# A change to a kernel

A Trainium2 kernel in raw Bass. Each change is traced through the code before it is run; then its result is given, and at the end why.

## The inputs

From the reference program:

~~~python
D_MODEL = 1024
BATCH = 1
SEQ = 1024
DEPTH = 2
CTX_LEN = 256
GRID_W = 64
D_BRANCH = D_MODEL // 2
N_EVEN = (DEPTH + 1) // 2
N_ODD = DEPTH // 2
POOL_WINDOWS = (2, 4, 8, 16)
POOL_GROUP = D_BRANCH // len(POOL_WINDOWS)
SHORT_CONV_W = 3
RWKV_HEAD = 64
RWKV_HEADS = D_BRANCH // RWKV_HEAD
D_DECAY_LORA = 32
D_AAA_LORA = 32
D_GATE_LORA = 96
CONF_CONV_W = 31
EVEN_IN = 6 * D_BRANCH
ODD_IN = 8 * D_BRANCH
NORM_EPS = 1e-6
LNX_EPS = 64e-5
CONF_LN_EPS = 1e-5
_first_inputs = first_inputs
_narrow_inputs = first_inputs
DEPTH_2 = 1
N_ATT_HEADS = 8
ATT_HEAD_DIM = 64
ATT_WIDTH = N_ATT_HEADS * ATT_HEAD_DIM
KV_LATENT = 128
IDX_HEADS = 4
IDX_DIM = 64
TOPK_MAX = 256
Q_BLOCK = 128
N_MLP_GROUPS = 8
MLP_GROUP_DIM = 64
MLP_WIDTH = N_MLP_GROUPS * MLP_GROUP_DIM
CHUNK = 128
MIX_WIDTH = ATT_WIDTH + MLP_WIDTH
D_FF = 2816
DEEPNORM_ALPHA = float((2 * DEPTH_2) ** 0.25)
DEEPNORM_BETA = float((8 * DEPTH_2) ** -0.25)
LN_EPS = 1e-5
_first_inputs_2 = second_inputs
def setup_inputs(seed=0):
    out = dict(first_inputs(seed))
    for name, value in second_inputs(seed + 1).items():
        if name != "x":
            out[name + "_2"] = value
    return out
def setup_inputs(seed=0):
    import zlib
    import numpy as np
    out = dict(_drawn_inputs(seed))
    spreads = {}
    factors = {'kv_norm_g_2': 2.745}
    for name, (base, spread) in spreads.items():
        noise = np.random.default_rng([zlib.crc32(name.encode()), seed]).standard_normal(out[name].shape)
        drawn = base * np.exp(spread * noise) if base else spread * noise
        out[name] = __import__('jax').numpy.asarray(drawn.astype(out[name].dtype))
    for name, factor in factors.items():
        out[name] = (out[name] * factor).astype(out[name].dtype)
    return out
~~~

## The kernel

This version passes the check below. Parts that the changes do not touch are left out, as marked.

~~~python
from contextlib import ExitStack, contextmanager
import itertools
import concourse.bass as bass
import numpy as np
from concourse import mybir
P = 128
D = 1024
KD = D // P
SEQ = 1024
CTX = 256
T = SEQ + CTX
DB = 512
JB = DB // P
# ... lines 14 to 27 left out
HALF = 64
# ... lines 29 to 42 left out
        self.base = 0
class Link:
    def __init__(self, eng, sem):
        self.eng, self.sem, self.loop, self.here = eng, sem, 0, 0
    def __call__(self, ins):
        self.here += 1
        ins.then_inc(self.sem.h, 1)
# ... lines 50 to 63 left out
def program(nc, A):
# ... lines 65 to 78 left out
    with root:
        def sb(ctx, name, shape):
            return ctx.enter_context(nc.sbuf_tensor(name, shape, fp32))
        def sem(name):
            return Sem(nc, root, name)
        PS = root.enter_context(nc.psum_tensor("PS", [P, 8 * 512], fp32))
        def bank(b, n=512, at=0):
            return PS[:, b * 512 + at:b * 512 + at + n]
        xT = sb(root, "xT", [P, KD, T])
        vec = sb(root, "vec", [P, NV])
        ident = sb(root, "ident", [P, P])
# ... lines 90 to 109 left out
        o_ready = sem("o_ready")
# ... lines 111 to 173 left out
        with ExitStack() as ctx:
# ... lines 175 to 181 left out
            with nc.Block("setup") as block:
                @block.sync
                def _(sp):
# ... lines 185 to 189 left out
                    sp.dma_start(ident[:, :], A["ident"]).then_inc(consts_in.h, 16)
# ... lines 191 to 237 left out
        class Parts:
            def __init__(self, ctx, name, kt, width):
                self.high = ctx.enter_context(nc.sbuf_tensor(f"{name}_high", [P, kt, width], fp32r))
                self.low = ctx.enter_context(nc.sbuf_tensor(f"{name}_low", [P, kt, width], fp32r))
# ... lines 242 to 245 left out
        class Weights:
            def __init__(self, ctx, name, kt):
                self.raw = sb(ctx, f"{name}_raw", [P, 2, kt, P])
                self.high = ctx.enter_context(nc.sbuf_tensor(f"{name}_wh", [P, 2, kt, P], fp32r))
                self.low = ctx.enter_context(nc.sbuf_tensor(f"{name}_wl", [P, 2, kt, P], fp32r))
            def load(self, sp, n, s, src, kt=None):
                sp.wait_ge(w_low[s].h, w_low[s].base + n)
                sp.dma_start(self.raw[:, s, 0:kt], src).then_inc(w_loaded[s].h, 16)
# ... lines 254 to 282 left out
        class Cut:
# ... lines 284 to 299 left out
            def on_act(self, act):
                for c, (t, w) in enumerate(self.chunks):
                    self.await_chunk(act, c)
                    for k in range(self.kt):
                        high_part(self.parts.high[:, k, t:t + w], self.src[:, k, t:t + w]).then_inc(high_ready.h, 1)
# ... lines 305 to 325 left out
        class Norm(Cut):
# ... lines 327 to 405 left out
            def on_act(self, act):
                for c, (t, w) in enumerate(self.chunks):
                    if self.centre and c in self.late():
                        self.root(act, c)
                    for k in range(KD):
                        act.wait_ge(scaled.h, self.at(scaled) + self.count(c, k))
                        high = self.parts.high[:, k, t:t + w]
                        if self.bias is None:
                            ins = high_part(high, self.t(c, k))
                        else:
                            ins = nc.scalar.activation(high, self.t(c, k), ACT.Identity, bias=self.bias(k, c))
                        ins.then_inc(high_ready.h, 1)
# ... lines 418 to 425 left out
            def on_dve(self, dve):
                for c, (t, w) in enumerate(self.chunks):
# ... lines 428 to 430 left out
                    for k in range(KD):
                        dve.wait_ge(high_ready.h, high_ready.base + self.count(c, k))
                        low, high = self.parts.low[:, k, t:t + w], self.parts.high[:, k, t:t + w]
                        if self.bias is None:
                            ins = low_part(low, self.t(c, k), high)
                        else:
                            ins = nc.vector.scalar_tensor_tensor(low, self.t(c, k), self.bias(k, c), high.bitcast(fp32),
                                                                 ALU.add, ALU.subtract)
                        ins.then_inc(parts_ready.h, 1)
# ... lines 440 to 558 left out
        def deepnorm_update(m, t, w, at, alpha=ALPHA):
            x = xT[:, m, t:t + w]
            return nc.vector.scalar_tensor_tensor(x, x, alpha, PS[:, at:at + w], ALU.mult, ALU.add)
        def in_e_stage(parts, head):
# ... lines 563 to 565 left out
            PW = (SEQ // LINE) * LW + CTX + 16
# ... lines 567 to 587 left out
            with ExitStack() as ctx:
# ... lines 589 to 601 left out
                with nc.Block("in_e") as block:
# ... lines 603 to 666 left out
                    def _(act):
                        def finish(m):
# ... lines 669 to 676 left out
                            elif q == VB:
                                if i:
                                    act.wait_ge(yb_stored.h, yb_stored.base + 16 * i)
                                nc.scalar.activation(yb, psum(m), ACT.Copy).then_inc(evacuated[s].h, 1)
# ... lines 681 to 699 left out
                    def _(dve):
# ... lines 701 to 710 left out
                        def finish(m):
                            i, q = tiles[m]
                            s = m % 2
                            done = evacuated[s].h, evacuated[s].base + m // 2 + 1
                            if q in (U, GC, GB):
                                dve.wait_ge(tile_done[s].h, tile_done[s].base + m // 2 + 1)
                            if q == U:
# ... lines 718 to 721 left out
                                nc.vector.tensor_copy(*tail).then_inc(done[0], 1)
                                dve.wait_ge(*done)
# ... lines 724 to 726 left out
                                src, n, width = pad, 1, PW
                                while n < window:
# ... lines 729 to 731 left out
                                    src, n = win, 2 * n
# ... lines 733 to 742 left out
                            elif q == GC:
# ... lines 744 to 748 left out
                                nc.vector.tensor_tensor(*tail, ALU.mult).then_inc(done[0], 1)
                                dve.wait_ge(*done)
# ... lines 751 to 757 left out
                            elif q == GB:
                                pool_rows(i, 2)
                                nc.vector.tensor_tensor(yb, yb, psum(m), ALU.mult).then_inc(done[0], 1)
                                dve.wait_ge(*done)
                            elif q == ZB:
                                dve.wait_ge(*done)
                                nc.vector.tensor_tensor(yb, yb, sz[:, :], ALU.mult).then_inc(yb_ready.h, 1)
                        def matvec(r):
                            dve.wait_ge(rest_in[r % 2].h, rest_in[r % 2].base + 16 * (r // 2 + 1))
                            for w in range(1 if r >= 24 else 2):
                                ins = nc.vector.tensor_tensor_reduce(
                                    out=junk, in0=slots[:, r % 2], in1=cs[:, w], scale=1.0, scalar=0.0, op0=ALU.mult,
                                    op1=ALU.add, accum_out=rest[:, r, w:w + 1])
                                if w == 0 and r < 24:
                                    link(ins)
                            ins.then_inc(rest_done.h, 1)
# ... lines 774 to 810 left out
        def mix_stage():
# ... lines 812 to 814 left out
            with ExitStack() as ctx:
# ... lines 816 to 850 left out
                with nc.Block("mix") as block:
# ... lines 852 to 871 left out
                    def mixed_to(q, n):
                        at, arr, mus, j = tiles[q]
                        return um[:, n, j, :] if arr is None else zout[:, (q - JB) % ZOUT, :]
                    @block.scalar
                    def _(act):
                        def rest(q):
# ... lines 878 to 887 left out
                            for n, mu in enumerate(mus):
                                nc.scalar.activation(mixed_to(q, n), zin[:, s, 1:PAD_T + 1], ACT.Copy,
# ... lines 890 to 914 left out
                        for n, (lo, hi, f) in enumerate(((0, 64, ACT.Tanh), (64, P, ACT.Copy))):
                            act.wait_ge(M["low_done"], 3)
                            nc.scalar.activation(hid[lo:hi, :], PS[lo:hi, 0:PAD_T], f).then_inc(M["hid_ready"], 1)
# ... lines 918 to 1000 left out
                    def _(pe):
                        pe.wait_ge(loaded.h, loaded.base + 96)
                        for j in range(JB):
                            pe.wait_ge(M["mixed"], 3 * j + 3)
                            for c, (t, w) in enumerate(PAD_CHUNKS):
                                for n in range(2):
                                    lo = 64 * n
                                    nc.tensor.matmul(PS[lo:lo + 64, t:t + w], low1[:, j, lo:lo + 64],
# ... lines 1009 to 1056 left out
        def scan_stage():
            NC = P // HALF
# ... lines 1059 to 1067 left out
            T_V, T_A, T_B, T_K = range(4)
            halves = [slice(0, HALF), slice(HALF, P)]
            with ExitStack() as ctx:
                tin = sb(ctx, "scan_tin", [P, 12, JB, P])
                AR = sb(ctx, "AR", [P, 2, 2, JB, NC, 2, HALF])
                Bc = sb(ctx, "Bc", [P, JB, NC, 2, HALF])
                Kc = sb(ctx, "Kc", [P, JB, NC, 2, HALF])
                Vc = sb(ctx, "Vc", [P, JB, NC, 2, HALF])
# ... lines 1076 to 1082 stand in the diff
                LMK = sb(ctx, "LMK", [P, NC, 2 * JB, P])
                X0 = sb(ctx, "X0", [P, NC, 2 * JB, HALF])
                XT0 = sb(ctx, "XT0", [P, NC, 2 * JB, HALF])
                X = sb(ctx, "X", [P, NC, 2 * JB, HALF])
                XT = sb(ctx, "XT", [P, NC, 2 * JB, HALF])
                TT = sb(ctx, "TT", [P, NC, 2 * JB, HALF])
# ... lines 1089 to 1091 left out
                WT = sb(ctx, "WT", [P, NC, 2, JB, HALF])
                ST = sb(ctx, "ST", [P, 2, JB, HALF])
                osb = sb(ctx, "osb", [P, 2, JB, P])
                reset = sb(ctx, "reset", [P, JB, P])
                masks = sb(ctx, "masks", [P, M_LEVELS + 2 * (LEVELS - 1), HALF])
                names = ("cum_ready", "exp_ready", "prepared", "v_ready", "transposed", "tok_ready", "products", "masked",
                         "t_done", "t_ready", "x_done", "x_ready", "xt_done", "xt_ready", "akv_done", "akv_ready",
                         "wt_done", "wt_ready", "uv_done", "uv_ready", "sa_done", "sa_ready", "r_done", "u_done", "st_ready",
                         "o_done")
# ... lines 1101 to 1106 left out
                def tokens(c, d):
                    return halves[own_half(c, d)]
# ... lines 1109 to 1115 left out
                with nc.Block("scan") as block:
                    @block.sync
                    def _(sp):
# ... lines 1119 to 1121 left out
                        to = tin[:, :].rearrange("p f j t -> p (f j) t")
                        def load_turn(fwd, bwd):
                            for lo, hi, at, t in ((0, 6, 0, fwd), (6, 10, 0, bwd), (10, 12, 6, bwd)):
                                sp.dma_start(to[:, lo * JB:hi * JB, :],
                                             flat_in[:, at * JB:(at + hi - lo) * JB, t:t + P])\
# ... lines 1127 to 1134 left out
                    def _(dve):
                        link = Link(dve, dve_step)
                        link(nc.vector.memset(ST[:, :, :, :], 0.0))
# ... lines 1138 to 1147 left out
                        def prepare(g, p):
# ... lines 1149 to 1177 left out
                            for d in range(2):
                                f = lambda q: tin[:, 6 * d + q]
                                part = Kc[:, :].rearrange("p j c d t -> p (j c d t)")[:, d * 512:d * 512 + 512]\
# ... lines 1181 to 1186 left out
                            for d in range(2):
                                dve.wait_ge(S["exp_ready"], g * 2 + (d + 1))
                                for c in ((slice(0, NC),), (1, 0))[d]:
                                    q = c if d == 0 else 1 - c
                                    f = lambda x: x.rearrange("p j (q t) -> p j q t", q=NC)[:, :, q]
                                    nc.vector.tensor_tensor(Kc[:, :, c, d], f(tin[:, 6 * d + k_]), f(cum[:, d]),
                                                            ALU.mult)
                                    nc.vector.tensor_tensor(Bc[:, :, c, d], f(tin[:, 6 * d + aa]), f(cum[:, d]),
                                                            ALU.mult)
                                    yield
                                    nc.vector.scalar_tensor_tensor(AR[:, p, 0, :, c, d], f(tin[:, 6 * d + kk]), -1.0,
                                                                   f(E1[:, d]), ALU.mult, ALU.mult)
                                    last = nc.vector.tensor_tensor(AR[:, p, 1, :, c, d], f(tin[:, 6 * d + r]),
                                                                   f(cex[:, d]), ALU.mult)
                                last.then_inc(S["prepared"], 1)
# ... lines 1202 to 1204 left out
                        def body(g, p, out):
# ... lines 1206 to 1210 left out
                            def decayed(dst, c, b):
                                dst = dst[:, c].rearrange("p u (q t) -> p (u q) t", q=2)
                                src = PS[:, b * 512:(b + 2) * 512].rearrange("p (u t) -> p u t", t=HALF)
                                for q, m in ((0, M_STRICT), (1, M_INCL)):
                                    ins = nc.vector.copy_predicated(
                                        dst[:, q::2], masks[:, m].unsqueeze(1).to_broadcast([P, 2 * JB, HALF])
                                        .bitcast(mybir.dt.int32), src[:, q::2])
                                return ins
                            def pairs_turned(c, b):
                                src = PS[:, b * 512:(b + 2) * 512].rearrange("p (u t) -> p u t", t=HALF)
                                return nc.vector.copy_predicated(
                                    XT0[:, c], masks[:, M_PAIR_T].unsqueeze(1).to_broadcast([P, 2 * JB, HALF])
                                    .bitcast(mybir.dt.int32), src[:, 0::2])
                            def pairs(h):
                                dst = X0[:, :].rearrange("p c (h j) t -> p c h j t", h=2)[:, :, h]
                                src = bank(2 + h).rearrange("p (c j t) -> p c j t", c=NC, j=JB)
                                m = masks[:, M_PAIR].unsqueeze(1).unsqueeze(1).to_broadcast([P, NC, JB, HALF])
                                return nc.vector.copy_predicated(dst, m.bitcast(mybir.dt.int32), src)
# ... lines 1229 to 1237 left out
                            for lv in range(1, LEVELS + 1):
                                for c in range(NC):
                                    dve.wait_ge(S["t_done"], g * T_DONE + (2 + 2 * c if lv == 1 else
                                                                           4 + 8 * (lv - 2) + 4 * c + 4))
                                    if lv == 1:
                                        m = masks[:, M_QUAD].unsqueeze(1).to_broadcast([P, 2 * JB, HALF])
                                        ins = nc.vector.tensor_tensor(
                                            TT[:, c], bank(2 + 2 * c).rearrange("p (u t) -> p u t", t=HALF), m,
                                            ALU.mult)
                                    else:
# ... lines 1248 to 1250 left out
                                        ins = nc.vector.tensor_tensor(
                                            TT[:, c].rearrange("p (h j) t -> p h j t", h=2),
                                            by_head(two_banks(2 + 2 * c, 256)), m, ALU.mult)
                                    ins.then_inc(S["t_ready"], 1)
# ... lines 1255 to 1261 left out
                            for c in range(NC):
# ... lines 1263 to 1271 left out
                                st = ST[:, :, :, :]
# ... lines 1273 to 1276 left out
                                nc.vector.tensor_tensor(st, st, factor.unsqueeze(3).to_broadcast([P, 2, JB, HALF]),
                                                        ALU.mult).then_inc(S["st_ready"], 1)
# ... lines 1279 to 1281 left out
                    def _(act):
                        link = Link(act, act_step)
                        def exponentials(g, p, d):
                            act.wait_ge(S["cum_ready"], g * 2 + (d + 1))
                            link(nc.scalar.activation(E1[:, d], cex[:, d], ACT.Exp, scale=-EXP_HALF))
                            yield
                            link(nc.scalar.activation(cex[:, d], cum[:, d], ACT.Exp, scale=-EXP_HALF))
                            yield
                            nc.scalar.activation(cum[:, d], cum[:, d], ACT.Exp, scale=EXP_HALF)
# ... lines 1291 to 1299 stand in the diff
                            def move(dst, src, done, n, ready):
# ... lines 1301 to 1311 stand in the diff
                                    xt_n = g * XT_DONE + (8 * (lv - 1) + 4 * c + 4)
                                    if lv == 1:
                                        move(flat(X, c), bank(2 + 2 * c), "x_done", g * X_DONE + (2 + 2 * c), "x_ready")
                                        act.wait_ge(S["xt_done"], xt_n)
                                        nc.scalar.activation(by_head(XT)[:, 0], bank(6 + c, 256), ACT.Copy)
                                        nc.scalar.activation(by_head(XT)[:, 1], bank(3 + 2 * c, 256), ACT.Copy)\
                                            .then_inc(S["xt_ready"], 1)
                                    elif lv < LEVELS:
                                        move(by_head(X), two_banks(2 + 2 * c, 256), "x_done",
                                             g * X_DONE + (4 + 8 * (lv - 2) + 4 * c + 4), "x_ready")
                                        move(flat(XT, c), bank(6 + c), "xt_done", xt_n, "xt_ready")
                                    else:
                                        move(by_head(XT), two_banks(2 + 2 * c, 256), "xt_done", xt_n, "xt_ready")
                                    if lv == 2:
                                        move(flat(AKV, c), bank(c), "akv_done", g * (2 * NC) + (2 * c + 2), "akv_ready")
                                    if lv in (3, 4):
                                        for _ in range(2):
                                            next(exps[lv - 3], None)
                                for e in exps[0:max(lv - 2, 0)]:
                                    for _ in e:
                                        pass
                            for c in range(NC):
# ... lines 1334 to 1349 stand in the diff
                                t = out * P if d == 0 else out * -P + (SEQ - P)
                                act.dma_start(scan_out[d][:, :, t:t + P], osb[:, d]).then_inc(scan_stored.h, 16)
                        all_turns(body)
                        link.end()
                        act.wait_ge(scan_stored.h, scan_stored.base + 32 * MAIN_TURNS)
                    @block.gpsimd
                    def _(pool):
                        def join_values(g):
                            pool.wait_ge(scan_in_sem.h, g * LOADS + (scan_in_sem.base + LOADS))
                            for d in range(2):
                                for c in range(NC):
                                    nc.gpsimd.tensor_copy(Vc[:, :, c, d], tin[:, 6 * d + 2, :, tokens(c, d)])\
                                        .then_inc(S["v_ready"], 1)
                        join_values(0)
                        def body(g, p, out):
                            if g != LAST:
                                join_values(g + 1)
# ... lines 1367 to 1391 stand in the diff
                                    ins = nc.tensor.matmul(bank(b + h, P, j * P)[dp], src[hp, j, c, d],
                                                           AR[hp, p, :, j, c, d], start=True, stop=True)
                                    if j == JB - 1:
                                        ins.then_inc(S[done], 1)
                            def lower_products():
                                for c in range(NC):
                                    for j, h, d in units:
                                        hp, dp = halves[h], halves[d]
                                        ins = nc.tensor.matmul(bank(2 + h, HALF, (c * JB + j) * HALF)[dp],
                                                               AR[hp, p, 0, j, c, d], Bc[hp, j, c, d], start=True,
                                                               stop=True)
                                        if c == NC - 1 and j == JB - 1:
                                            ins.then_inc(S["products"], 1)
                            def within(b, lhsT, rhs_, done):
                                for j, h, d in units:
                                    u, dp = unit_at(j, h), halves[d]
                                    ins = nc.tensor.matmul(bank(b, HALF, u * HALF)[dp], lhsT[dp, u], rhs_(dp, u, j, h),
                                                           start=True, stop=True)
                                    if j == JB - 1 and h == 1:
                                        ins.then_inc(S[done], 1)
                            def spread(place, src, lhsT, rhs_, done):
                                for j, h, d in units:
                                    u, at = unit_at(j, h), halves[src(h, d)]
                                    b, n, to = place(h, d)
                                    ins = nc.tensor.matmul(bank(b, HALF, (n + j) * HALF)[halves[to]], lhsT[at, u],
                                                           rhs_[at, u], start=True, stop=True)
                                    if j == JB - 1:
                                        ins.then_inc(S[done], 1)
                            same = lambda h, d: d
                            crossed = lambda h, d: d ^ h
                            def t_products(lv, c):
                                if lv == 1:
                                    pe.wait_ge(S["masked"], g * BANKS_FREED + (2 + c))
                                    within(2 + 2 * c, LMB[:, c, :, 0:HALF], lambda dp, u, j, h: X0[dp, c, u], "t_done")
# ... lines 1426 to 1430 left out
                            def x_products(lv, c):
                                if lv == 1:
                                    pe.wait_ge(S["masked"], g * BANKS_FREED + 3)
                                    if c == 0:
                                        pe.wait_ge(S["tok_ready"], g * 8 + 8)
# ... lines 1436 to 1438 left out
                                if lv == 1:
                                    within(2 + 2 * c, XT0[:, c], lambda dp, u, j, h: TT[dp, c, u], "x_done")
                                    spread(lambda h, d: ((6 + c, 3 + 2 * c)[h], 0, d ^ h), same, TT[:, c], XT0[:, c],
                                           "xt_done")
                                elif lv < LEVELS:
                                    spread(lambda h, d: (2 + 2 * c + h, 0, d), crossed, XT[:, c], TT[:, c], "x_done")
# ... lines 1445 to 1455 stand in the diff
                            decayed_products(0, Kc, 0, "products")
                            t_products(1, 1)
                            x_products(1, 0)
                            pe.wait_ge(S["masked"], g * BANKS_FREED + 4)
                            decayed_products(1, Kc, 0, "products")
                            x_products(1, 1)
                            for lv in range(2, LEVELS + 1):
                                for c in range(NC):
                                    t_products(lv, c)
                                if lv == 2:
                                    for c in range(NC):
# ... lines 1467 to 1492 stand in the diff
                                    if not first_turn:
                                        pe.wait_ge(S["st_ready"], g * NC)
                                else:
                                    pe.wait_ge(S["st_ready"], g * NC + c)
                                for j, h, d in units:
                                    hp, dp = halves[h], halves[d]
                                    ins = nc.tensor.matmul(bank(h, HALF, j * HALF)[dp], WT[hp, c, d, j], ST[hp, d, j],
                                                           start=True, stop=True)
                                    if j == JB - 1:
                                        ins.then_inc(S["sa_done"], 1)
# ... lines 1503 to 1529 stand in the diff
            stored[0].base += 32 * MAIN_TURNS
            o_ready.base += 4 * MAIN_TURNS
        def rwkv_out_stage(yT):
            OF, OB, R, K, V, A0, A1, G, Z = range(9)
            ZC_AT = 16
            with ExitStack() as ctx:
# ... lines 1536 to 1543 left out
                with nc.Block("rwkv_out") as block:
                    @block.sync
                    def _(sp):
                        sp.dma_start(head_ones[:, :], A["head_ones"]).then_inc(heads_in_place.h, 16)
                        for j in range(JB):
# ... lines 1549 to 1557 left out
                            for n, src in enumerate(srcs):
                                sp.dma_start(tin[:, s, n], src).then_inc(slot_in[s].h, 16)
# ... lines 1560 to 1626 left out
        def in_o_stage(parts, head):
# ... lines 1628 to 1646 left out
            with ExitStack() as ctx:
# ... lines 1648 to 1652 left out
                with nc.Block("in_o") as block:
# ... lines 1654 to 1658 left out
                    def _(pe):
# ... lines 1660 to 1672 left out
                        def sums(banks, x, done, wait):
                            for c, (t, w) in enumerate(MAIN_CHUNKS):
# ... lines 1675 to 1678 left out
                                last.then_inc(done.h, 1)
# ... lines 1680 to 1741 left out
                    def _(dve):
                        def taps():
                            for j in range(JB):
# ... lines 1745 to 1747 left out
                                done = 1
                                for tap in range(TAPS):
# ... lines 1750 to 1754 left out
                                    dve.wait_ge(conv_done.h, conv_done.base + TAPS * j + done)
# ... lines 1756 to 1758 left out
                                    done += 1
# ... lines 1760 to 2004 left out
        def mixer_stage(mT, head):
# ... lines 2006 to 2031 left out
            with ExitStack() as mixer:
# ... lines 2033 to 2078 left out
                with ExitStack() as ctx:
# ... lines 2080 to 2103 left out
                    with nc.Block("in_2") as block:
# ... lines 2105 to 2122 left out
                        def _(pe):
# ... lines 2124 to 2135 left out
                            def unit(u):
# ... lines 2137 to 2141 left out
                                hp = slice(h % 2 * 64, h % 2 * 64 + 64)
# ... lines 2143 to 2145 left out
                            def sums(banks, x, count, ready, need, done):
                                for c, (t, w) in enumerate(MAIN_CHUNKS):
# ... lines 2148 to 2151 left out
                                    last.then_inc(done, 1)
# ... lines 2153 to 2172 left out
                            for m in range(2, n_tiles):
# ... lines 2174 to 2196 left out
                                if m in MIX_AFTER:
                                    first = MIX_AFTER[m][0] == 0
                                    if first:
                                        pe.wait_ge(S["v_ready"], 8)
# ... lines 2201 to 2208 left out
                        def _(act):
# ... lines 2210 to 2243 left out
                            for m, _ in enumerate(steps):
# ... lines 2245 to 2252 left out
                                if m == VAR_AFTER:
# ... lines 2254 to 2257 left out
                                    for c, (t, w) in enumerate(MAIN_CHUNKS):
                                        for j in range(4):
                                            act.wait_ge(S["v_scaled"], 4 * c + j + 1)
                                            x = vz[:, j, t:t + w]
                                            nc.scalar.activation(x, x, ACT.Identity, bias=v("gmlp_ln_b_2", j))\
                                                .then_inc(S["v_ready"], 1)
# ... lines 2264 to 2274 left out
                        def _(dve):
# ... lines 2276 to 2278 left out
                            def add_unit(u):
# ... lines 2280 to 2282 left out
                                if h == 0:
                                    ins = nc.vector.tensor_scalar(out, rl[:, u % 4, 0:w], wis[:, b, 0:1], None, ALU.mult)
                                else:
                                    ins = nc.vector.scalar_tensor_tensor(out, rl[:, u % 4, 0:w], wis[:, b, h:h + 1], out,
                                                                         ALU.mult, ALU.add)
                                ins.then_inc(S["unit_summed"], 1)
# ... lines 2289 to 2304 left out
                            for m, _ in enumerate(steps):
                                if m == 3:
                                    dve.wait_ge(S["mx_loaded"], 16 * 5)
                                    ws = scratch(4, 4).rearrange("p k (g t) -> p k g t", g=2)
                                    for g in range(2):
                                        ins = nc.vector.tensor_tensor(ws[:, :, g, :], ws[:, :, g, :],
                                                                      tri.unsqueeze(1).to_broadcast([P, 4, P]),
                                                                      ALU.mult)
                                    ins.then_inc(S["ws_masked"], 1)
# ... lines 2314 to 2371 left out
                osb = sb(mixer, "att_rescaled_o", [P, 2, DB])
# ... lines 2373 to 2395 left out
                with nc.Block("attention") as block:
# ... lines 2397 to 2402 left out
                    def _(pe):
# ... lines 2404 to 2443 left out
                        for h in range(NH):
                            hp = slice(h % 2 * 64, h % 2 * 64 + 64)
# ... lines 2446 to 2470 left out
                    def _(act):
# ... lines 2472 to 2475 left out
                        def turned(n):
                            p = n // 2
                            if p >= 2:
                                act.wait_ge(S["a_latent"], p - 1)
                            for t, k0, count in steps_of(n):
                                act.wait_ge(S["a_transposed"], t + 1)
                                nc.scalar.activation(pT[:, p % 2, k0:k0 + count, n % 2, :],
                                                     bank(4 + t % 2, count * P).rearrange("p (k t) -> p k t", k=count),
                                                     ACT.Copy).then_inc(S["a_turned"], 1)
                        for n in range(STEPS):
# ... lines 2486 to 2507 left out
                            if n % 2 == 1 and 0 <= (n - 3) // 2 < PAIRS:
# ... lines 2509 to 2512 left out
                                nc.scalar.activation(lat[:, p % 2].rearrange("p h t -> p (h t)"),
                                                     bank(6, 2 * P, p % 2 * 2 * P), ACT.Copy).then_inc(S["a_latcopy"], 1)
# ... lines 2515 to 2639 left out
def constants():
    i = np.arange(P)
    same_head = (i[:, None] // 64 == i[None, :] // 64)
    before = (i[:, None] < i[None, :])
# ... lines 2644 to 2650 left out
    row, col = h[:, None], h[None, :]
    both = lambda m: np.concatenate([m, m.T]) * 1.0
# ... lines 2653 to 2658 left out
    for w in POOL_WINDOWS:
        for length in (LINE, CTX):
            t = np.arange(length)
            lo, hi = np.clip(t - w // 2, 0, length), np.clip(t - w // 2 + w, 0, length)
# ... lines 2663 to 2673 left out
    def tiles(w, order=None):
# ... lines 2675 to 2717 left out
~~~

## The check

Each version is built for the chip and then run in the instruction-level simulator with its race detector on. The run must end, and the outputs must be finite and agree with the reference within bounds. A version can fail by a data race, a semaphore race, a deadlock, NaN or inf, wrong values, a read of memory that it has not written, or a refusal by the build. The simulator fills memory that was never written with NaN and refuses most reads of bytes that still belong to an earlier tile. The race detector takes semaphore waits and drains, with what follows from them, as order. Queue order serves between TensorE's matmuls and transposes, except in the row-tile case below; on another engine it does not order a compute instruction's write after an earlier compute instruction's read, whatever the distance. It also counts as data races, when nothing orders them, two engines on one PSUM bank and 32-partition quadrant, reads included; two matmuls from different row tiles of one tiling mode into one bank and quadrant; and two Pool instructions in which different Q7 cores both read or both write the same 16 partitions, the cores being counted from each operand's start partition. A wait on an engine's compute instruction covers its earlier compute instructions. Most reads of SBUF or PSUM bytes last written under another tensor's name are refused, padding included.

## Change 1, to the kernel above

~~~diff
--- before.py
+++ after.py
@@ -1076,7 +1076,7 @@
                 cum = sb(ctx, "cum", [P, 2, JB, P])
                 cex = sb(ctx, "cex", [P, 2, JB, P])
                 E1 = sb(ctx, "E1", [P, 2, JB, P])
-                tok = sb(ctx, "tok", [P, 4, NC, JB, P])
+                tok = sb(ctx, "tok", [P, 2, 4, NC, JB, P])
                 plog = sb(ctx, "plog", [P, 2, 2, 2, JB, NC])
                 fold = sb(ctx, "fold", [P, 2, NC, 2, JB])
                 LMB = sb(ctx, "LMB", [P, NC, 2 * JB, P])
@@ -1291,9 +1291,15 @@
                             yield
                             nc.scalar.activation(fold[:, p, :, d], fold[:, p, :, d], ACT.Exp, scale=-EXP_HALF)\
                                 .then_inc(S["exp_ready"], 1)
+                        def copy_turned(g, p, lo, hi):
+                            for n in range(lo, hi):
+                                act.wait_ge(S["transposed"], g * 8 + (n + 1))
+                                nc.scalar.activation(tok[:, p, n // 2, n % 2].rearrange("p j k -> p (j k)"), bank(6 + n % 2),
+                                                     ACT.Copy).then_inc(S["tok_ready"], 1)
                         for d in range(2):
                             for _ in exponentials(0, 0, d):
                                 pass
+                        copy_turned(0, 0, 0, 8)
                         def body(g, p, out):
                             last = g == LAST
                             exps = [iter(()) if last else exponentials(g + 1, 1 - p, d) for d in range(2)]
@@ -1301,11 +1307,9 @@
                                 act.wait_ge(S[done], n)
                                 nc.scalar.activation(dst, src, ACT.Copy).then_inc(S[ready], 1)
                             flat = lambda x, c: x[:, c].rearrange("p u t -> p (u t)")
-                            for m in range(4):
-                                for c in range(NC):
-                                    n = 2 * m + c
-                                    move(tok[:, m, c].rearrange("p j k -> p (j k)"), bank(n), "transposed",
-                                         g * 8 + (n + 1), "tok_ready")
+                            def keep_turned(lo, hi):
+                                if not last:
+                                    copy_turned(g + 1, 1 - p, lo, hi)
                             for lv in range(1, LEVELS + 1):
                                 for c in range(NC):
                                     by_head = lambda x: x[:, c].rearrange("p (h j) t -> p h (j t)", h=2)
@@ -1334,16 +1338,20 @@
                                 move(WT[:, c].rearrange("p d j t -> p d (j t)"), two_banks(2 + 2 * c, 256), "wt_done",
                                      g * (4 * NC) + (4 * c + 4), "wt_ready")
                                 move(flat(UV, c), bank(6 + c), "uv_done", g * (2 * NC) + (2 * c + 2), "uv_ready")
+                            keep_turned(0, 4)
                             if out is None:
+                                keep_turned(4, 8)
                                 return
                             if out:
                                 act.wait_ge(scan_stored.h, out * 32 + scan_stored.base)
                             for c in range(NC):
+                                if c:
+                                    keep_turned(4, 8)
                                 act.wait_ge(S["o_done"], out * (4 * NC) + (4 * c + 4))
                                 for d in range(2):
-                                    b = 4 + 2 * c + d
                                     nc.scalar.activation(osb[:, d, :, tokens(c, d)],
-                                                         bank(b, 256).rearrange("p (j t) -> p j t", j=JB), ACT.Copy)\
+                                                         bank(4 + c, 256, d * 256).rearrange("p (j t) -> p j t", j=JB),
+                                                         ACT.Copy)\
                                         .then_inc(o_ready.h, 1)
                             act.wait_ge(o_ready.h, o_ready.base + out * 4 + 4)
                             for d in range(2):
@@ -1367,25 +1375,24 @@
                         all_turns(body)
                     @block.tensor
                     def _(pe):
+                        def turn_over(g, p, lo, hi):
+                            if lo == 0:
+                                for d in range(2):
+                                    pe.wait_ge(S["prepared"], g * 2 + (d + 1))
+                                pe.wait_ge(S["v_ready"], g * 4 + 4)
+                            for n in range(lo, hi):
+                                m, c = n // 2, n % 2
+                                if n >= 2:
+                                    pe.wait_ge(S["tok_ready"], g * 8 + (n - 1))
+                                for j in range(JB):
+                                    src = (Vc[:, j], AR[:, p, 0, j], Bc[:, j], Kc[:, j])[m][:, c]
+                                    ins = nc.tensor.transpose(bank(6 + n % 2, P, j * P), src.rearrange("p d t -> p (d t)"),
+                                                              ident[:, :])
+                                ins.then_inc(S["transposed"], 1)
+                        turn_over(0, 0, 0, 8)
                         def body(g, p, out):
                             last_turn = g == LAST
                             first_turn = g == 0
-                            for d in range(2):
-                                pe.wait_ge(S["prepared"], g * 2 + (d + 1))
-                            pe.wait_ge(S["v_ready"], g * 4 + 4)
-                            def turned(m, c, j):
-                                return (Vc[:, j], AR[:, p, 0, j], Bc[:, j], Kc[:, j])[m][:, c]\
-                                    .rearrange("p d t -> p (d t)")
-                            for m in range(4):
-                                for c in range(NC):
-                                    b = 2 * m + c
-                                    if m == 1 and c == 0 and not first_turn:
-                                        pe.wait_ge(S["st_ready"], g * NC)
-                                    if m == 2 and c == 0 and out is not None:
-                                        pe.wait_ge(o_ready.h, o_ready.base + out * 4)
-                                    for j in range(JB):
-                                        ins = nc.tensor.transpose(bank(b, P, j * P), turned(m, c, j), ident[:, :])
-                                    ins.then_inc(S["transposed"], 1)
                             def decayed_products(c, src, b, done):
                                 for j, h, d in units:
                                     hp, dp = halves[h], halves[d]
@@ -1445,11 +1452,12 @@
                                     spread(lambda h, d: (6 + c, h * JB, d ^ h), crossed, TT[:, c], XT[:, c], "xt_done")
                                 else:
                                     spread(lambda h, d: (2 + 2 * c + h, 0, d), crossed, TT[:, c], XT[:, c], "xt_done")
-                            pe.wait_ge(S["tok_ready"], g * 8 + 2)
                             decayed_products(0, Bc, 0, "products")
-                            pe.wait_ge(S["tok_ready"], g * 8 + 4)
+                            if not first_turn:
+                                pe.wait_ge(S["st_ready"], g * NC)
                             lower_products()
-                            pe.wait_ge(S["tok_ready"], g * 8 + 6)
+                            if out is not None:
+                                pe.wait_ge(o_ready.h, o_ready.base + out * 4)
                             decayed_products(1, Bc, 4, "products")
                             t_products(1, 0)
                             pe.wait_ge(S["masked"], g * BANKS_FREED + 1)
@@ -1467,26 +1475,27 @@
                                         if c == 0:
                                             pe.wait_ge(S["masked"], g * BANKS_FREED + 5)
                                         within(c, LMK[:, c, :, 0:HALF],
-                                               lambda dp, u, j, h: tok[dp, T_V, c, j, halves[h]], "akv_done")
+                                               lambda dp, u, j, h: tok[dp, p, T_V, c, j, halves[h]], "akv_done")
                                 for c in range(NC):
                                     x_products(lv, c)
-                            def across(b, lhsT, rhs_, done, inc, start=True, stop=True, begin=False):
+                            def across(b, lhsT, rhs_, done, inc, start=True, stop=True, begin=False, packed=False):
                                 for j, h, d in units:
                                     hp = halves[h]
-                                    ins = nc.tensor.matmul(bank(b + d, HALF, j * HALF)[hp], lhsT(j, h, d), rhs_(j, h, d),
+                                    to = bank(b, HALF, d * 256 + j * HALF) if packed else bank(b + d, HALF, j * HALF)
+                                    ins = nc.tensor.matmul(to[hp], lhsT(j, h, d), rhs_(j, h, d),
                                                            start=start if not begin else j == 0, stop=stop,
                                                            skip_group_check=True)
                                     if inc and j == JB - 1:
                                         ins.then_inc(S[done], 1)
                             for c in range(NC):
                                 pe.wait_ge(S["xt_ready"], g * (2 * LEVELS) + (2 * (LEVELS - 1) + c + 1))
-                                across(2 + 2 * c, lambda j, h, d: tok[halves[d], T_A, c, j, halves[h]],
+                                across(2 + 2 * c, lambda j, h, d: tok[halves[d], p, T_A, c, j, halves[h]],
                                        lambda j, h, d: XT[halves[d], c, unit_at(j, h)], "wt_done", True)
                                 pe.wait_ge(S["akv_ready"], g * NC + (c + 1))
                                 within(6 + c, XT[:, c], lambda dp, u, j, h: AKV[dp, c, u], "uv_done")
                             for c in range(NC):
                                 end = last_turn and c == NC - 1
-                                o_bank = 4 + 2 * c
+                                o_bank = 4 + c
                                 if c == 0:
                                     pe.wait_ge(S["wt_ready"], g * NC + 2)
                                     pe.wait_ge(S["uv_ready"], g * NC + 2)
@@ -1503,27 +1512,31 @@
                                 if out is not None:
                                     for j, h, d in units:
                                         hp = halves[h]
-                                        ins = nc.tensor.matmul(bank(o_bank + d, HALF, j * HALF)[hp], ST[hp, d, j],
-                                                               AR[hp, p, 1, j, c, d], start=j == 0,
+                                        ins = nc.tensor.matmul(bank(o_bank, HALF, d * 256 + j * HALF)[hp], ST[hp, d, j],
+                                                               AR[hp, p, 1, j, c, d], start=j == 0 and d == 0,
                                                                stop=False, skip_group_check=True)
                                         if j == JB - 1 and d == 1:
                                             ins.then_inc(S["r_done"], 1)
+                                if not last_turn:
+                                    turn_over(g + 1, 1 - p, 4 * c, 4 * c + 2)
                                 if not end:
-                                    across(2, lambda j, h, d: tok[halves[d], T_K, c, j, halves[h]],
-                                           lambda j, h, d: tok[halves[d], T_V, c, j, halves[h]], None, False,
+                                    across(2, lambda j, h, d: tok[halves[d], p, T_K, c, j, halves[h]],
+                                           lambda j, h, d: tok[halves[d], p, T_V, c, j, halves[h]], None, False,
                                            stop=False, begin=True)
                                 pe.wait_ge(S["sa_ready"], g * NC + (c + 1))
                                 if not end:
-                                    across(2, lambda j, h, d: tok[halves[d], T_B, c, j, halves[h]],
+                                    across(2, lambda j, h, d: tok[halves[d], p, T_B, c, j, halves[h]],
                                            lambda j, h, d: SA[halves[d], c, unit_at(j, h)], "u_done", True, start=False)
                                 if out is not None:
                                     pe.wait_ge(S["r_done"], out * (2 * NC) + (2 * c + 2))
-                                    across(o_bank, lambda j, h, d: tok[halves[d], T_V, c, j, halves[h]],
+                                    across(o_bank, lambda j, h, d: tok[halves[d], p, T_V, c, j, halves[h]],
                                            lambda j, h, d: LMK[halves[d], c, unit_at(j, h), HALF:P], None, False,
-                                           start=False, stop=False)
+                                           start=False, stop=False, packed=True)
                                     across(o_bank, lambda j, h, d: SA[halves[d], c, unit_at(j, h)],
                                            lambda j, h, d: LMB[halves[d], c, unit_at(j, h), HALF:P], "o_done", True,
-                                           start=False)
+                                           start=False, packed=True)
+                                if not last_turn:
+                                    turn_over(g + 1, 1 - p, 4 * c + 2, 4 * c + 4)
                         all_turns(body)
             loaded.base += 32
             slot_in[0].base += LOADS * (LAST + 1)
~~~

### Trace

1. The hunks in order.
- `tok` gains a parity axis: `[P, 2, 4, NC, JB, P]`, SBUF.
- ACT: new `copy_turned` reads `bank(6 + n % 2)`, waits on `transposed`, writes `tok[:, p, ...]`, increments `tok_ready`; prologue call `copy_turned(0, 0, 0, 8)`.
- ACT body: the eight `move`s at the turn's start are replaced by `keep_turned`.
- ACT tail: `keep_turned(0, 4)`, `keep_turned(4, 8)`; `osb` is read from `bank(4 + c, 256, d * 256)`.
- PE: new `turn_over` into banks 6 and 7; prologue call; the old transposes go, with their waits on `prepared`, `v_ready`, `st_ready`, `o_ready`.
- PE: `tok_ready` waits 2, 4, 6 go; `st_ready` and `o_ready` waits are placed again.
- `tok` reads gain `p`; `across` gains `packed`; `o_bank = 4 + c`.
- Output group `start=j == 0 and d == 0`; two `turn_over(g + 1, ...)` calls per `c`.

2. Space. With NC = 128/64 = 2 and JB = 4, `tok` grows from 4·2·4·128·4 = 16384 to 32768 bytes per partition. Printed tensors after the change, in bytes: `xT` 40960, `ident` 512, `tin` 24576, `AR` 16384, `Bc`/`Kc`/`Vc` 12288, `cum`/`cex`/`E1` 12288, `tok` 32768, `plog` and `fold` 384, `LMB` and `LMK` 16384, five X-type tensors 20480, `WT` 4096, `ST` 2048, `osb` 4096, `reset` 2048: 189312, about 185 KiB. The Trainium skill, "SBUF — State Buffer", gives about 208 KiB usable. `AKV`, `UV`, `SA`, `masks`, `vec` and any outer tensors are left out, so the total cannot be formed; three more X-type tensors would bring it near 197 KiB. The risk stays open.

3. Can `transposed` and `tok_ready` deadlock? Prologue: PE n = 0, 1 run freely; n = 2 waits `tok_ready >= 1`, which ACT's n = 0 copy gives after `transposed >= 1`. Each n waits for the copy of n − 2, the previous reader of the same bank. For G = g + 1, PE issues n 0–1, 2–3 in c = 0 and 4–5, 6–7 in c = 1; eight increments per turn, matching `g * 8`. ACT copies 0–3, then waits `o_done` for c = 0, then copies 4–7, then waits `o_done` for c = 1. PE's c = 0 `o_done` precedes its n = 2–3 and depends on no ACT work beyond `uv_ready`. n = 4 waits `8G + 3`, given inside `keep_turned(0, 4)`. On the last turn both sides skip. These two counters form no cycle.

4. Does `prepared` for G arrive in time? `turn_over(G, lo=0)` waits `prepared >= 2G + 2` inside c = 0 of turn g. `prepare` needs `exp_ready` for G, which ACT gives at levels 3 and 4. Where DVE drives `prepare(g + 1)` relative to its `sa_ready` and `st_ready` work is left out. `join_values(g + 1)` shows only a wait on `scan_in_sem`.

5. Banks 6, 7 at n = 0, 1 of G. The last users are the `uv_done` matmuls and ACT's `move(flat(UV, c), bank(6 + c), ...)`. `pe.wait_ge(S["uv_ready"], g * NC + 2)` at c = 0 stands before the transposes, so both copies are complete.

6. Banks 6, 7 at the start of the next turn. `x_products(1, 0)` writes `bank(6 + c)` after `pe.wait_ge(S["tok_ready"], g * 8 + 8)`, which is kept. That wait also orders every `tok` read, all of which come later. Clean.

7. Packed output group. `start=j == 0 and d == 0` fires once per h at j = 0, d = 0. The Trainium skill, "PSUM — Partial Sum Buffer", states that a first matmul clears the bits of the whole bank on the quadrants it writes. The d = 1 columns 256–511 then find clear bits and overwrite, provided d = 0 comes first at j = 0 in `units`, whose definition is left out. The values hold on that order.

8. Do two row tiles now meet in one bank? In `across`, both operands start at `halves[d]`: `tok[halves[d], p, T_V, c, j, halves[h]]` and `LMK[halves[d], ...]`, each 64 partitions. So d picks the row tile (0 or 64). The output is `to[hp]`, so h picks the quadrants. Before, `bank(b + d, ...)` put d = 0 and d = 1 in different banks. With `packed=True`, `to = bank(b, HALF, d * 256 + j * HALF)`. For c = 0, j = 0, h = 0: d = 0 writes bank 4, columns 0–63, partitions 0–63 from row tile 0; d = 1 writes bank 4, columns 256–319, partitions 0–63 from row tile 64. The loop `for j, h, d in units` holds no wait, and the first packed call has `inc` False. The same PSUM page warns that different row tiles may not access one bank at once; the check counts this for two matmuls of one tiling mode into one bank and quadrant, and there does not accept queue order across row tiles. Whatever the order of `units`, each (j, h) has both d in one call. The passing code avoids it everywhere: `within` and `decayed_products` tie row tile to output half or to bank, and `pe.wait_ge(S["r_done"], ...)` exists to separate the `ST[hp]` matmuls from these. This is a PSUM conflict on every schedule, at the first turn with `out is not None`.

9. The `ST[hp, d, j]` matmuls into `bank(o_bank, ...)[hp]` use row tile h and output half h, so packing d there is harmless.

10. Removed waits at the turn's start. `decayed_products(0, Bc, 0, ...)` writes banks 0, 1, last read for `sa_ready`, which PE awaited in the previous turn's c = 1. Banks 2, 3 are covered by the moved `st_ready` wait; banks 4, 5 by the moved `o_ready` wait. `prepared` for turn g was awaited in the previous turn's `turn_over`. Those close.

11. Write-after-read on single-buffered `Vc`, `Bc`, `Kc`. The transposes of turn G now read them in the tail of turn g, after `prepared` and `v_ready`. They are overwritten for G + 1 during turn G; what gates those writes is left out, for `Vc` the load behind `scan_in_sem`. No finding from printed lines.

12. Weighing. A space refusal would come first but cannot be shown; the printed sum leaves over 20 KiB for unseen tensors. A deadlock through `prepared` is possible only on unseen lines. The row-tile conflict in the packed `across` calls follows from printed lines and holds on every schedule. The forecast is a data race, the PSUM bank conflict in bank 4 at the first turn that produces output.

Verdict before the run: it fails with a data race (chance of passing: 4 in 100).

### Result

The version failed with a data race.

~~~text
PsumBankConflict: PSUM bank conflict (core 0): PE WRITE(PS) and the earlier PE WRITE(PS) both use PSUM bank 4, partitions 0-31, and nothing orders them: the earlier instruction is PE instruction #6569 and engine PE is only synchronized with PE instructions through #6528. PSUM collision: two Tensor Engine matmuls from different row tiles (stationary operands at SBUF partitions 0 and 64, tiling mode 64x64) write the same PSUM bank quadrant (partitions 0-63 and 0-63) without ordering. The PE array runs different row tiles of one tiling mode concurrently; on trn2 this is NRT error 1004 (PSUM_COLLISION) at 4 or more fp32 columns per matmul and silently wrong sums at 1-2 columns.
Prior Instruction I-11831 :  PE Matmult wait:S[r_done]>=2 out=[dt.float32@PS_set+2048:[[4096, 64], [1, 64]]] in=[dt.float32@LMK_set+64:[[2048, 64], [1, 64]], dt.float32@tok_set:[[8192, 64], [1, 64]]] start_tensor_calc=False stop_tensor_calc=False tile_size=(64, 64) tile_position=(0, 0) 
Current Instruction I-11832 :  PE Matmult out=[dt.float32@PS_set+2304:[[4096, 64], [1, 64]]] in=[dt.float32@LMK_set+131136:[[2048, 64], [1, 64]], dt.float32@tok_set+524288:[[8192, 64], [1, 64]]] start_tensor_calc=False stop_tensor_calc=False tile_size=(64, 64) tile_position=(64, 0) 
~~~

## Trying a fix

Step 8 found it: I-11831 (row tile 0, LMK, tok) and I-11832 (row tile 64) both write bank 4, partitions 0-63. Each d needs its own bank; turn_over keeps 6 and 7, so both c share 4 and 5 by columns, with c = 1 waiting for the c = 0 copies.

~~~diff
--- before.py
+++ after.py
@@ -1351,5 +1351,5 @@
                                 for d in range(2):
                                     nc.scalar.activation(osb[:, d, :, tokens(c, d)],
-                                                         bank(4 + c, 256, d * 256).rearrange("p (j t) -> p j t", j=JB),
+                                                         bank(4 + d, 256, c * 256).rearrange("p (j t) -> p j t", j=JB),
                                                          ACT.Copy)\
                                         .then_inc(o_ready.h, 1)
@@ -1479,8 +1479,8 @@
                                 for c in range(NC):
                                     x_products(lv, c)
-                            def across(b, lhsT, rhs_, done, inc, start=True, stop=True, begin=False, packed=False):
+                            def across(b, lhsT, rhs_, done, inc, start=True, stop=True, begin=False, at=0):
                                 for j, h, d in units:
                                     hp = halves[h]
-                                    to = bank(b, HALF, d * 256 + j * HALF) if packed else bank(b + d, HALF, j * HALF)
+                                    to = bank(b + d, HALF, at + j * HALF)
                                     ins = nc.tensor.matmul(to[hp], lhsT(j, h, d), rhs_(j, h, d),
                                                            start=start if not begin else j == 0, stop=stop,
@@ -1496,5 +1496,5 @@
                             for c in range(NC):
                                 end = last_turn and c == NC - 1
-                                o_bank = 4 + c
+                                o_bank = 4
                                 if c == 0:
                                     pe.wait_ge(S["wt_ready"], g * NC + 2)
@@ -1511,8 +1511,10 @@
                                         ins.then_inc(S["sa_done"], 1)
                                 if out is not None:
+                                    if c:
+                                        pe.wait_ge(o_ready.h, o_ready.base + out * 4 + 2)
                                     for j, h, d in units:
                                         hp = halves[h]
-                                        ins = nc.tensor.matmul(bank(o_bank, HALF, d * 256 + j * HALF)[hp], ST[hp, d, j],
-                                                               AR[hp, p, 1, j, c, d], start=j == 0 and d == 0,
+                                        ins = nc.tensor.matmul(bank(o_bank + d, HALF, c * 256 + j * HALF)[hp], ST[hp, d, j],
+                                                               AR[hp, p, 1, j, c, d], start=j == 0,
                                                                stop=False, skip_group_check=True)
                                         if j == JB - 1 and d == 1:
@@ -1532,8 +1534,8 @@
                                     across(o_bank, lambda j, h, d: tok[halves[d], p, T_V, c, j, halves[h]],
                                            lambda j, h, d: LMK[halves[d], c, unit_at(j, h), HALF:P], None, False,
-                                           start=False, stop=False, packed=True)
+                                           start=False, stop=False, at=c * 256)
                                     across(o_bank, lambda j, h, d: SA[halves[d], c, unit_at(j, h)],
                                            lambda j, h, d: LMB[halves[d], c, unit_at(j, h), HALF:P], "o_done", True,
-                                           start=False, packed=True)
+                                           start=False, at=c * 256)
                                 if not last_turn:
                                     turn_over(g + 1, 1 - p, 4 * c + 2, 4 * c + 4)
~~~

Row tile d now writes bank 4 + d only, and r_done still parts the ST matmuls from it. At c = 1 the o_ready count out * 4 + 2 follows o_done for c = 0, so it orders both row tiles and ACT's reads before start clears the finished group's bits. ACT reaches those copies needing only c = 0 work, hence no cycle. The unseen gates of prepare and Vc remain the chief risk. Chance of passing: 85 in 100.

The patched version passed the check.

The patched version passes, which confirms that the pair no longer meets and that the added wait closes no cycle in the simulator; it was not run on a chip. The patch cures the fault. It gives up the layout with a separate output bank for each `c`, though the outputs still use only banks 4 and 5, and it gives up the overlap of the c = 1 output matmuls with ACT's c = 0 copies. A bank for each d was a choice: a wait between the two would also order them. The change of banks and the added wait were not tested apart.

## Why change 1 failed

The rule stands in the Trainium skill, "PSUM — Partial Sum Buffer": different row tiles may not access one PSUM bank at the same time, and it is up to software to synchronise them. Before the change, `bank(b + d, ...)` gave each row tile of `across` its own bank, and the `r_done` wait parted them from the `ST` matmuls.

By the skill page a chip would raise error 1004 at 64 columns per matmul (not run).

The trace in hindsight. Step 8 decided the case and holds: it named the bank, the quadrants, the columns and both row tiles before the run.

The result settles step 2: the build accepted the doubled `tok`. It supports step 7's open order of `units`, since the message shows d = 0 directly before d = 1 at j = 0, h = 0. Steps 4 and 11, and the reader of banks 0 and 1 in step 10, rested on left-out lines; the patched version leaves those waits unchanged and ends clean in the simulator. The trace named no second fault, and the runs showed none.

To carry over. When matmul outputs are repacked into fewer PSUM banks, check which loop index picks the operands' start partition. Within one tiling mode, that index must still pick the bank or the output quadrant, unless a wait or an explicit drain separates the matmuls; separate columns are not enough.
